# A change to a kernel

A Trainium2 kernel in Tile. Each change is traced through the code before it is run; then its result is given, and at the end why.

## The inputs

From the reference program:

~~~python
D_MODEL = 1024
BATCH = 1
SEQ = 512
DEPTH = 2
D_MIX = D_MODEL
CONV_W = D_MIX // 4
CONV_K = 31
POOL_W = D_MIX // 4
POOL_WINDOWS = (2, 4, 8, 16)
POOL_G = 4
POOL_GW = POOL_W // POOL_G
HEAD_DIM = 64
ATTN_W = D_MIX // 2
N_HEADS = ATTN_W // HEAD_DIM
IDX_HEADS = 4
IDX_DIM = 64
TOPK_MAX = 256
Q_BLOCK = 128
ROPE_THETA = 10000.0
PLE_DIM = 256
EPS = 1e-6
SPLITS = (CONV_W, CONV_W, CONV_W,
          POOL_W, POOL_W,
          ATTN_W, ATTN_W, ATTN_W, ATTN_W,
          IDX_HEADS * IDX_DIM, IDX_DIM, IDX_HEADS)
D_IN = 3 * CONV_W + 2 * POOL_W + 4 * ATTN_W + IDX_HEADS * IDX_DIM + IDX_DIM + IDX_HEADS
N_META = 16
H_A = 4
QK_NOPE = 128
QK_ROPE = 64
V_DIM = 128
Q_LORA = 256
KV_LORA = 128
H_B = 8
N_B = 64
RW = H_B * N_B
DECAY_LORA = 64
AAA_LORA = 64
GATE_LORA = 128
VRES_LORA = 32
RWKV_GN_EPS = 64e-5
MIX = H_A * V_DIM + RW
MLA_COLS = Q_LORA + KV_LORA + QK_ROPE
RWKV_COLS = 3 * RW + 2 * DECAY_LORA + 2 * AAA_LORA + GATE_LORA
IN_COLS = MLA_COLS + RWKV_COLS
def setup_inputs(seed=0):
    out = dict(first_inputs(seed))
    for name, value in second_inputs(seed + 1).items():
        if name != "x":
            out[name + "_2"] = value
    return out
def setup_inputs(seed=0):
    import zlib
    import numpy as np
    out = dict(_drawn_inputs(seed))
    spreads = {}
    factors = {'conv_dw_b': 4.052,
     'conv_ln_b': 8.0,
     'conv_pw_b': 4.11,
     'pool_b': 4.48,
     'mla_q_norm_2': 8.0,
     'mla_kv_norm_2': 4.697,
     'mla_out_norm_2': 6.317,
     'rwkv_w2_2': 4.129,
     'rwkv_k_k_2': 8.0,
     'rwkv_k_a_2': 4.715,
     'rwkv_gn_g_2': 8.0,
     'rwkv_gn_b_2': 8.0,
     'rwkv_v0_2': 3.174,
     'rwkv_v1_2': 2.749,
     'rwkv_v2_2': 2.78,
     'moe_b_group_2': 8.0,
     'moe_b_expert_2': 8.0}
    for name, (base, spread) in spreads.items():
        noise = np.random.default_rng([zlib.crc32(name.encode()), seed]).standard_normal(out[name].shape)
        drawn = base * np.exp(spread * noise) if base else spread * noise
        out[name] = __import__('jax').numpy.asarray(drawn.astype(out[name].dtype))
    for name, factor in factors.items():
        out[name] = (out[name] * factor).astype(out[name].dtype)
    return out
~~~

## The kernel

This version passes the check below. Parts that the changes do not touch are left out, as marked.

~~~python
import math
from contextlib import ExitStack
import numpy as np
import concourse.bass as bass
import concourse.tile as tile
from concourse import mybir
F32 = mybir.dt.float32
F32R = mybir.dt.float32r
I32 = mybir.dt.int32
AF = mybir.ActivationFunctionType
ALU = mybir.AluOpType
AX = mybir.AxisListType
PSUM = bass.MemoryType.PSUM
DRAM = bass.MemoryType.DRAM
D = 1024
S = 512
NM = 16
L2 = 528
HALF = 264
# ... lines 20 to 46 left out
ROWS = 576
TT = [(0, 16), (16, 128), (144, 128), (272, 128), (400, 128)]
# ... lines 49 to 51 left out
    for t, (t0, n) in enumerate(TT):
# ... lines 53 to 57 left out
def shape_constants2():
# ... lines 59 to 76 left out
    for lev in range(3, 6):
# ... lines 78 to 80 left out
        for d in range(2):
            T = low if (d == 0) == (lev < 5) else low.T
# ... lines 83 to 154 left out
class K:
    def __init__(self, tc, A, es):
        self.tc, self.nc, self.A = tc, tc.nc, A
        self.dr = es.enter_context(tc.tile_pool(name="dr", bufs=1, space=DRAM))
# ... lines 159 to 166 left out
    def t(self, tag, shape, bufs, dt=F32):
        self.n += 1
        return self.sb.tile(list(shape), dt, tag=tag, name=f"{tag}_{self.n}", bufs=bufs)
    def ps(self):
        self.n += 1
        return self.pp.tile([128, 512], F32, tag="ps", name=f"ps_{self.n}", bufs=self.nps)
# ... lines 173 to 175 left out
    def w8(self):
        return self.g_tile("w8", [128, 2304], self.NW)
# ... lines 178 to 181 left out
    def sm(self):
        return self.t("sm", [128, 8], 24)
# ... lines 184 to 201 left out
    def load_cols(self, w, c0, n, kt=8):
        t = self.w8()
        v = t[:, :kt * n].rearrange("p (k c) -> p k c", k=kt)
        self.nc.sync.dma_start(v, w[:, c0:c0 + n].rearrange("(k p) c -> p k c", p=128))
        return v
    def evac(self, out, ps, eng="v"):
# ... lines 208 to 256 left out
        ps = self.ps()
# ... lines 258 to 262 left out
        ps = self.ps()
# ... lines 264 to 277 left out
    def first_layer(self, l, h):
        nc, A = self.nc, self.A
# ... lines 280 to 290 left out
        def normed(t):
            nt = self.b4()
            nc.vector.scalar_tensor_tensor(nt, h[t], rs[:, t:t + 1], grow, op0=ALU.mult, op1=ALU.mult)
            return nt
# ... lines 295 to 298 left out
        ps = self.zT(wk, 0, nT, 68)
# ... lines 300 to 378 left out
        yT = [None] * 4 + [self.a() for _ in range(4)]
# ... lines 380 to 391 left out
        def dense():
# ... lines 393 to 410 left out
            for j in range(2):
# ... lines 412 to 426 left out
                for half in range(2):
                    r = slice(half * 64, half * 64 + 64)
                    sm = sums[(2, 4, 8, 16)[2 * j + half]]
# ... lines 430 to 462 left out
            cs = []
# ... lines 464 to 483 left out
        taps, fill = conv_taps(), dense()
        credit = 0.0
        for t in range(4):
            nk = (t + 1) * 128
            for hp in range(4):
                mx, nb, sm, rc = self.sm(), self.sm(), self.sm(), self.sm()
# ... lines 490 to 519 left out
                while credit > 0 and fill is not None:
                    c = next(fill, "end")
                    if c == "end":
                        fill = None
                    else:
                        credit -= c
        for _ in fill or ():
# ... lines 527 to 530 left out
        for j in (2, 3, 0, 1, 4, 5, 6, 7):
            nc.scalar.activation(yh[:, j], yT[j], AF.Copy)
            (nc.vector if j > 3 else nc.gpsimd).tensor_tensor(yl[:, j], yT[j], yh[:, j].bitcast(F32), op=ALU.subtract)
        for c in range(4):
            wt = self.split_cols(A["w_out"][l], c * 256, 256)
            cc = slice(c * 256, c * 256 + 256)
# ... lines 537 to 542 left out
        hT = self.transposed(lambda t: h[t])
# ... lines 544 to 546 left out
        for c in range(4):
            wt = self.split_cols(A["ple_gate_w"][l], c * 256, 256)
            for t in range(4):
                cc = slice(c * 256, c * 256 + 256)
# ... lines 551 to 553 left out
                for kk in range(8):
                    self.mm3(pg[:, :256], [x[:, kk, t * 128:(t + 1) * 128] for x in hT], [x[:, kk] for x in wt], kk == 0, kk == 7)
# ... lines 556 to 560 left out
    def psa(self, tag, bufs):
        self.n += 1
        return self.pp.tile([128, 512], F32, tag=tag, name=f"{tag}_{self.n}", bufs=bufs)
# ... lines 564 to 570 left out
    def first_block(self):
        nc = self.nc
        h = []
        for t in range(4):
            x = self.b4()
            nc.sync.dma_start(x, self.A["x"][t * 128:(t + 1) * 128])
            h.append(x)
        self.constants("const1", W1C, CONST1.shape[1])
        for l in range(2):
# ... lines 580 to 599 stand in the diff
        r = self.row_tile()
        self.nc.sync.dma_start(r[:, :n], src.to_broadcast([128, n]))
        return r
    def stats(self, q, x, n, st):
        nc = self.nc
        mean, sq, va, rs = [st[:n, i:i + 1] for i in range(2, 6)]
        nc.vector.tensor_scalar(mean, st[:n, 0:1], st[:n, 1:2], -1.0 / D, op0=ALU.add, op1=ALU.mult)
        nc.scalar.activation(q[:n], x[:n], AF.Square, bias=mean, accum_out=sq)
        nc.gpsimd.tensor_scalar(va, sq, 1.0 / D, 1e-5, op0=ALU.mult, op1=ALU.add)
        self.rsq(rs, va)
    def normed(self, q, x, n, st):
        self.nc.vector.tensor_scalar(q[:n], x[:n], st[:n, 2:3], st[:n, 5:6], op0=ALU.add, op1=ALU.mult)
    @staticmethod
    def staged(tiles, *stages):
        for i in range(len(tiles) + len(stages) - 1):
            for k, f in enumerate(stages):
                if 0 <= i - k < len(tiles):
                    f(tiles[i - k])
    def scaled(self, out, q, n, g, b, fast=False):
        nc = self.nc
        nc.vector.tensor_tensor(out[:n], q[:n], g[:n], op=ALU.mult)
# ... lines 621 to 627 stand in the diff
        hT, hs = self.hT_tiles(), self.rows_in_dram(0)
# ... lines 629 to 635 stand in the diff
            else:
                nc.sync.dma_start(x[:n], A["meta"])
                nc.scalar.activation(q[:n], x[:n], AF.Copy, accum_out=st[:n, 0:1])
            self.stats(q, x, n, st)
        def second(t):
            x, q, st = T[t]
            self.normed(q, x, TT[t][1], st)
            self.turned(q, t)
        def third(t):
            t0, n = TT[t]
            x, q, st = T[t]
            self.transposed2(hT, t)
            self.scaled(x, q, n, g, b)
            nc.sync.dma_start(hs[t0:t0 + n], x[:n])
        self.staged(range(5), first, second, third)
        return [hT[k // 2][:, k % 2] for k in range(8)], hs
    def rows_in_dram(self, j):
        return self.dr.tile([L2, D], F32, tag=f"hs{j}", name=f"hs{j}", bufs=1)
    def hT_tiles(self):
        return [self.gy() for _ in range(4)]
    def angles(self):
        nc = self.nc
        self.csd = self.dr.tile([2, 128, L2], F32, tag="csd", name="csd", bufs=1)
        pi = self.t("posi", [128, 512], 1, I32)
# ... lines 660 to 678 left out
        for j, x in enumerate((k, a)):
# ... lines 680 to 682 left out
    def turned(self, q, t):
        n = TT[t][1]
        self.tps[t] = [self.ps(), self.ps()]
        for i in range(8):
            self.nc.tensor.transpose(self.tps[t][i // 4][:, i % 4 * n:(i % 4 + 1) * n], q[:n, i * 128:(i + 1) * 128],
                                     self.c("ident")[:n, :n])
    def transposed2(self, hT, t):
        nc = self.nc
        t0, n = TT[t]
        for i in range(8):
            o, z = hT[i // 2][:, i % 2, t0:t0 + n], self.tps[t][i // 4][:, i % 4 * n:(i % 4 + 1) * n]
            if i % 2:
                nc.scalar.activation(o, z, AF.Identity, scale=self.pc("ng", i), bias=self.pc("nb", i))
            else:
                nc.vector.tensor_scalar(o, z, self.pc("ng", i), self.pc("nb", i), op0=ALU.mult, op1=ALU.add)
    def halves(self, lhs, rhs, m=128, start=True, stop=True, ps=None):
        ps = ps or [self.ps(), self.ps()]
        for k, (a, b) in enumerate(zip(lhs, rhs)):
# ... lines 701 to 704 left out
    def lnexp2(self, ps, scale, eps, out=None):
        nc = self.nc
        r = self.u()[:, :L2] if out is None else out
# ... lines 708 to 715 left out
    def proj_weights(self, l, tiles):
        wt = self.w8()[:, :2048].rearrange("p (j k c) -> p j k c", j=2, k=8)
        for j, i in enumerate(tiles):
            src = self.A["w_kpe"][l] if i == 3 else self.A["w_in_2"][l][:, (i * 128 if i < 3 else i * 128 - 64):][:, :128]
            self.nc.sync.dma_start(wt[:, j], src.rearrange("(k p) c -> p k c", p=128))
        return [wt[:, j] for j in range(len(tiles))]
    def proj_tile(self, w, hT):
        return self.halves([w[:, k] for k in range(8)], hT, ps=[self.sc(), self.sc()])
# ... lines 724 to 728 left out
    def shifted(self, i, w, hT):
        nc = self.nc
        ps = self.proj_tile(w, hT)
# ... lines 732 to 734 left out
        nc.vector.scalar_tensor_tensor(u[:, 1:], p[:, :-1], self.pc("mup", i), u[:, 1:], op0=ALU.mult, op1=ALU.add)
        nc.vector.scalar_tensor_tensor(u[:, :-1], p[:, 1:], self.pc("mun", i), u[:, :-1], op0=ALU.mult, op1=ALU.add)
# ... lines 737 to 743 stand in the diff
            for xs in ((i, 4 + i), (8 + i,)):
                if xs[0] in self.done:
                    continue
                ws = self.proj_weights(l, [4 + x for x in xs])
                for x, w in zip(xs, ws):
                    self.shifted(x, w, hT)
                    self.done.add(x)
                    yield 7.2
            if i == 1:
                for j in range(2):
                    ws = self.proj_weights(l, [2 * j, 2 * j + 1])
                    for x, w in enumerate(ws):
                        z = self.u()[:, :L2]
                        ps = self.proj_tile(w, hT)
                        self.both(z, ps)
                        nc.sync.dma_start(att[j, x], z)
# ... lines 760 to 766 stand in the diff
        w = self.u()[:, :L2]
        for x in range(2):
            xs = slice(x * HALF, (x + 1) * HALF)
            nc.vector.tensor_tensor(w[:, xs], ps[x][:, :HALF], sin[:, xs], op=ALU.mult)
        nc.gpsimd.tensor_tensor(o, z, cos, op=ALU.mult)
        nc.gpsimd.tensor_tensor(o, o, w, op=ALU.add)
    def rms_rows(self, tiles, gains, width):
        nc = self.nc
        sq = [self.u()[:, :L2] for _ in tiles]
# ... lines 776 to 780 left out
    def mla_inputs(self, l, att):
        nc, A = self.nc, self.A
# ... lines 783 to 786 left out
        for x, z in enumerate((cos, sin)):
# ... lines 788 to 791 left out
        yield 1.8
        self.rms_rows([ckv], [self.pc("kvn")], 128)
        yield 0.9
        wt = self.w8()
        uq = wt[:, :1536].rearrange("p (k c) -> p k c", k=2)
        nc.sync.dma_start(uq, A["w_uq"][l].rearrange("(k p) c -> p k c", p=128))
        self.qkd = self.dr.tile([4, 128, 2, L2], F32, tag="qkd", name=f"qkd_{l}", bufs=1)
        self.vd = self.dr.tile([L2, 512], F32, tag="vd", name=f"vd_{l}", bufs=1)
# ... lines 800 to 806 left out
        for j in range(2):
            z = up([uq[:, k, 512 + j * 128:640 + j * 128] for k in range(2)], cq, self.qpe[:, j])
            self.rope2(z, z, cos, sin)
            yield 3.0
# ... lines 811 to 820 left out
        for t, (t0, n) in enumerate(TT):
# ... lines 822 to 832 left out
    def mla(self, l, yd, last):
# ... lines 834 to 839 left out
        def scores(h, t):
            t0, n = TT[t]
# ... lines 842 to 849 left out
            sm, p = self.sm(), self.u()
# ... lines 851 to 862 left out
        def values(h, t, ps, o, p, dg):
            t0, n = TT[t]
# ... lines 865 to 883 left out
        for i, (h, t) in enumerate(units):
# ... lines 885 to 894 left out
            if i + 2 < len(units):
                ahead.append(scores(*units[i + 2]))
            values(h, t, *ahead.pop(0))
            yield 3.9
            if t < 4:
                continue
# ... lines 901 to 904 left out
            nc.sync.dma_start(yd[h], out)
            yield 1.0
# ... lines 907 to 921 left out
    def residual_values(self, l):
        nc, A = self.nc, self.A
        v1 = self.u()[:, :128].rearrange("p (k c) -> p k c", k=4)
        nc.sync.dma_start(v1, A["rwkv_v1"][l - 1].rearrange("(k p) c -> p k c", p=128))
        vl = self.big()
        self.v2, self.vlow = vl[:32, :512], vl[:32, 512:512 + L2]
        nc.sync.dma_start(self.v2, A["rwkv_v2"][l - 1])
        ps = [self.ps(), self.ps()]
        for i in range(4):
            vv = self.u()[:, :L2]
            nc.sync.dma_start(vv, self.rw[8 + i])
# ... lines 933 to 939 stand in the diff
        mup, mun = [self.pv2[:, P2[k]:P2[k] + 15] for k in ("mup", "mun")]
        nc.vector.tensor_tensor(self.mu0, mup, mun, op=ALU.add)
        nc.vector.tensor_scalar(self.mu0, self.mu0, -1.0, 1.0, op0=ALU.mult, op1=ALU.add)
        if l == 0:
            self.vfirst = self.dr.tile([4, 128, L2], F32, tag="vfirst", name="vfirst", bufs=1)
        first = (12, 0, 4, 8, 13, 14) if l == 0 else (12, 0, 4, 13, 8, 9, 10, 11, 14)
        low = [None] * 3
        self.side = self.dr.tile([5, 128, L2], F32, tag="side", name=f"side_{l}", bufs=1)
        self.done = set()
        for j in range(0, len(first), 2):
            for i, w in zip(first[j:j + 2], self.proj_weights(l, [4 + x for x in first[j:j + 2]])):
                u = self.shifted(i, w, hT)
# ... lines 952 to 959 left out
                    nc.sync.dma_start(self.side[4], u)
        self.v2 = self.vlow = None
# ... lines 962 to 971 stand in the diff
            while fill is not None and (n > 0 or all(x == "end" for x in state)):
                c = next(fill, "end")
                if c is None:
                    break
                if c == "end":
                    fill = None
                else:
                    n -= c
            for i, g in enumerate(pairs):
                if state[i] == "end":
                    continue
                if i and not self.RULES[state[i]](state[i - 1], state[i - 2] if i > 1 else "end"):
                    continue
                while not {i, 4 + i, 8 + i} <= self.done:
# ... lines 986 to 992 stand in the diff
             "invert": lambda a, b: a in ("double", "chain", "end") and b in ("chain", "end"),
             "double": lambda a, b: a in ("chain", "end") and b == "end",
             "chain": lambda a, b: True}
    PS = (4, 0)
    RATE = 3.8
    def rwkv_pair(self, l, i, low, v2, vlow, yd):
        nc, A = self.nc, self.A
        cs = slice(i * 128, (i + 1) * 128)
# ... lines 1001 to 1003 left out
        for j, k in enumerate(("rwkv_w2", "rwkv_a2")):
            for d in range(2):
                nc.sync.dma_start(wl[d * 64:d * 64 + 64, j, d], A[k][l][d * 64:d * 64 + 64, cs])
        rk = self.big()[:, :2 * L2].rearrange("p (j t) -> p j t", j=2)
        nc.sync.dma_start(rk, self.rw[i:i + 5:4].rearrange("j p t -> p j t"))
        R, Kk = rk[:, 0], rk[:, 1]
        vk = self.big()
# ... lines 1011 to 1016 left out
        else:
            vf, t = self.u()[:, :L2], self.u()[:, :L2]
            nc.sync.dma_start(vf, self.vfirst[i])
            ps = self.halves([v2[:, cs]], [vlow[:32]])
# ... lines 1021 to 1031 left out
        yield "go"
# ... lines 1033 to 1041 left out
        for d in range(2):
            x = self.big().rearrange("p (s n) -> p s n", s=2)
            kr.append(x)
            lw, P = x[:, 0], x[:, 1]
# ... lines 1046 to 1087 left out
        ps = self.halves([self.c("ones64")], [bonus])
        for x in range(2):
            xs = slice(x * HALF, (x + 1) * HALF)
# ... lines 1091 to 1094 left out
        ps, p8 = self.ps(), self.ps()
# ... lines 1096 to 1111 left out
        D, E = [self.t(x, [128, 2, 9, 8], 2) for x in ("d8", "e8")]
# ... lines 1113 to 1152 left out
        T, Sx = self.big(), self.big()
# ... lines 1154 to 1199 left out
        def products(g, left, right):
            ps = self.ps()
            for b in self.blocks(g):
                q, _, o = self.place(*b)
# ... lines 1204 to 1245 left out
        pc, py = self.ps(), self.ps()
# ... lines 1247 to 1249 left out
        for s in range(9):
# ... lines 1251 to 1253 left out
            with self.tc.high_priority(offset=self.AHEAD):
# ... lines 1255 to 1292 left out
                else:
                    nc.scalar.activation(UV[qs, s].rearrange("p d n -> p (d n)"), pu[qs, :256], AF.Copy, scale=-1.0)
                    for d, hh in four:
                        hs = slice(hh * 64, hh * 64 + 64)
                        nc.tensor.matmul(pH[hs, d * 64:d * 64 + 64], BT[d][:, s, hs], UV[:, s, d, hs], start=True, stop=True)
                    for hh in range(2):
                        hs = slice(hh * 64, hh * 64 + 64)
                        nc.vector.tensor_tensor(Hn[hs, :, hs], Hn[hs, :, hs], pH[hs].rearrange("p (d n) -> p d n", d=2), op=ALU.add)
            for hh in range(2):
                hs = slice(hh * 64, hh * 64 + 64)
                for d in range(2):
                    c = cc[d]
                    if c:
                        mm = [(UV[:, s, d, hs], GC[d][:, hh, s])]
                        if s:
                            mm.append((H[:, d, hs], kr[d][:, 1, c * 64:c * 64 + 64]))
                        for a, b in mm:
                            nc.tensor.matmul(py[hs, (c - 1) * 64:c * 64], a, b, start=s == 0, stop=s == 8 and b is mm[-1][1])
                if s == 8:
                    mm = [(UV[:, 0, 0, hs], GC[0][:, hh, 0, 48:]), (UV[:, 8, 1, hs], GC[1][:, hh, 8, 48:]),
                          (H[:, 1, hs], kr[1][:, 1, 48:64])]
                    for j, (a, b) in enumerate(mm):
                        nc.tensor.matmul(p0[hs], a, b, start=j == 0, stop=j == 2)
            if s < 8:
                H = Hn
                yield
# ... lines 1319 to 1321 left out
        yield
        ps = self.halves([self.c("ones64")], [y])
# ... lines 1324 to 1335 left out
        nc.sync.dma_start(wg, A["rwkv_g2"][l][:, cs])
        ps = self.halves([wg], [gate])
        out = self.y67()[:, 1] if i == 3 else y
        for x in range(2):
            xs = slice(x * HALF, (x + 1) * HALF)
            nc.vector.tensor_tensor(out[:, xs], ps[x][:, :HALF], y[:, xs], op=ALU.mult)
# ... lines 1342 to 1404 stand in the diff
        nc.sync.dma_start(br[:36, 0:1], A["moe_br"][l].rearrange("(c o) -> c o", o=1))
        g, b = self.row(A["ln1_g"][l:l + 1]), self.row(A["ln1_b"][l:l + 1])
        gain = self.pv2[:, P2["n1g"]:P2["n1g"] + 8]
        nc.gpsimd.tensor_tensor(wg, wr, gain[:, :, None].to_broadcast([128, 8, 36]), op=ALU.mult)
# ... lines 1409 to 1431 stand in the diff
            n = TT[t][1]
            q, st = T[t]
            self.normed(h[t], h[t], n, st)
# ... lines 1435 to 1439 left out
            self.turned(h[t], t)
        def third(t):
            t0, n = TT[t]
            hT = self.t("hTr", [128, 8, 128], 2)
            for g4 in range(2):
                self.evac(hT[:, 4 * g4:4 * g4 + 4, :n], self.tps[t][g4][:, :4 * n].rearrange("p (k c) -> p k c", k=4), "va"[g4])
            ps = self.ps()
            for k in range(8):
                nc.tensor.matmul(ps[:36, :n], wg[:, k], hT[:, k, :n], start=k == 0, stop=k == 7)
            lT = self.t("lgT", [36, 128], 2)
            nc.scalar.activation(lT[:, :n], ps[:36, :n], AF.Identity, bias=br[:36, 1:2])
            T[t] = ps, lT
        def fourth(t):
            n = TT[t][1]
            ps, lT = T[t]
            nc.tensor.transpose(ps[:n, 256:292], lT[:, :n], self.c("ident")[:36, :36])
            nc.vector.tensor_copy(lg[:n, t], ps[:n, 256:292])
# ... lines 1457 to 1463 stand in the diff
        return h, hd, lg
    def next_params(self, l):
        nc = self.nc
        self.pv2 = self.g_tile("pv2", [128, N_P2], 2)
        self.ph2 = self.g_tile("ph2", [128, N_P2], 2)
# ... lines 1469 to 1472 left out
    def moe(self, l, h, hd, lg, tiles, out=None):
        nc, tc, A = self.nc, self.tc, self.A
        zd = self.dr.tile([2 * L2, D], F32, tag="zd", name=f"zd_{l}", bufs=1)
# ... lines 1476 to 1492 left out
        nc.vector.tensor_reduce(gm, lg[:, :, :4], axis=AX.X, op=ALU.max)
        nc.vector.tensor_tensor(eq, lg[:, :, :4], bc(gm, 4), op=ALU.is_equal)
        gi = first_of(eq, io8, 4, "gi")
        nc.vector.tensor_tensor(ge, lg[:, :, :4], bc(gm, 4), op=ALU.subtract)
# ... lines 1497 to 1500 left out
        for t in range(5):
            nc.vector.tensor_tensor(el4[:, t], lg[:, t, 4:].rearrange("p (g e) -> p g e", g=4),
# ... lines 1503 to 1517 left out
        gt = self.t("gate", [128, 2, 5], 1)
# ... lines 1519 to 1540 left out
        T = slice(tiles[0], 5)
# ... lines 1542 to 1548 left out
        for k in range(2):
            nc.vector.tensor_tensor(ohr[:, k, T], OH[:, k, T], rank[:, T], op=ALU.mult)
        nc.vector.tensor_reduce(pf[:, :, T], ohr[:, :, T], axis=AX.X, op=ALU.add)
        for k in range(2):
            nc.vector.tensor_tensor(rk[:, k, T], self.c("iota64")[:, None].to_broadcast([128, nt, 64]),
                                    pf[:, k, T, None].to_broadcast([128, nt, 64]), op=ALU.is_equal)
        ps = self.ps()[:, :32].rearrange("p (c j) -> p c j", c=2)
        all_ = [(t, k) for t in tiles for k in range(2)]
        for q in range(2):
            for t, k in all_:
                n = TT[t][1]
                nc.tensor.matmul(ps[q * 64:q * 64 + 64], rk[:n, k, t], what[:n, k, t, :, q::2],
                                 start=(t, k) == all_[0], stop=(t, k) == all_[-1])
        idx = self.t("idx", [128, 16, 2], 1, I32)
        nc.vector.tensor_scalar(idx.rearrange("p j c -> p c j"), ps, float(NOROW), None, op0=ALU.add)
        for t in tiles:
            nc.scalar.activation(h[t][:TT[t][1]], h[t][:TT[t][1]], AF.Copy, scale=self.ALPHA)
        prev = []
        for j in range(16):
            x = self.rows()
            nc.vector.memset(x, 0.0)
            nc.gpsimd.indirect_dma_start(out=x, out_offset=None, in_=hd[:, :],
                                         in_offset=bass.IndirectOffsetOnAxis(ap=idx[:, j, 0:1], axis=0),
                                         bounds_check=L2 - 1, oob_is_err=False)
            xT = self.t("hTr", [128, 8, 128], 2)
            self.turn(xT, x)
            while len(self.weights) < 6 * j + 6:
                self.weights.append(self.load_w(*self.expert_weights(l)[len(self.weights)]))
            w1, w3, w2 = [self.weights[6 * j + 2 * k:6 * j + 2 * k + 2] for k in range(3)]
            y = self.expert_pair(xT, w1, w3, w2)
            ins = nc.gpsimd.indirect_dma_start(out=zd[:, :], out_offset=bass.IndirectOffsetOnAxis(ap=idx[:, j, 1:2], axis=0),
                                               in_=y, in_offset=None, bounds_check=2 * L2 - 1, oob_is_err=False)
            for p in prev:
                tc.declare_no_dep(ins.ins, p.ins, reason="other rows")
# ... lines 1583 to 1614 stand in the diff
        nc, tc, A = self.nc, self.tc, self.A
        ps = self.ps()
        for i, t in enumerate(tiles):
            m = TT[t][1]
            nc.tensor.matmul(ps[:, :32], self.c("ones")[:m], oh[:m, t], start=i == 0, stop=i == len(tiles) - 1)
        cnt, nb, pre = [self.t(x, [128, 32], 1) for x in ("cnt", "nb", "pre")]
        nc.vector.tensor_copy(cnt, ps[:, :32])
        nc.vector.tensor_scalar(nb, cnt, float(self.CAP), None, op0=ALU.is_gt)
        for th in range(self.CAP + 128, L2, 128):
            nc.vector.scalar_tensor_tensor(nb, cnt, float(th), nb, op0=ALU.is_gt, op1=ALU.add)
        nc.vector.tensor_tensor_scan(pre, self.c("ones")[:, :32], nb, 0.0, op0=ALU.mult, op1=ALU.add)
        more = self.t("more", [128, 4], 1)
        done = cnt
        nc.vector.tensor_scalar(done, pre, self.c("iotap"), None, op0=ALU.is_le)
        nc.vector.tensor_reduce(more[:, 0:1], done, axis=AX.X, op=ALU.add)
        nc.vector.tensor_copy(more[:, 3:4], pre[:, 31:32])
        nc.vector.tensor_tensor(done, done, pre, op=ALU.mult)
        nc.vector.tensor_reduce(more[:, 1:2], done, axis=AX.X, op=ALU.max)
        nc.vector.tensor_tensor(more[:, 1:2], self.c("iotap"), more[:, 1:2], op=ALU.subtract)
        nc.vector.tensor_scalar(more[:, 1:2], more[:, 1:2], 128.0, float(self.CAP), op0=ALU.mult, op1=ALU.add)
        nc.vector.tensor_copy(more[:, 2:3], more[:, 0:1])
        mi = self.t("morei", [128, 4], 1, I32)
        nc.vector.tensor_copy(mi, more)
        lst = self.dr.tile([self.EXTRA, 4], I32, tag="lst", name=f"lst_{l}", bufs=1)
        nc.sync.dma_start(lst, mi[:self.EXTRA])
        n = nc.values_load(mi[0:1, 3:4], min_val=0, max_val=self.EXTRA)
# ... lines 1641 to 1647 stand in the diff
            nc.sync.dma_start(codes, A["codes"])
            place = self.t("place", [128, 2, 5], 1, I32)
            T = slice(tiles[0], 5)
            for k in range(2):
                pl, ex = self.sm()[:, :5], self.sm()[:, :5]
                nc.vector.tensor_tensor(OH[:, k], OH[:, k], self.c("iota32")[:, None].to_broadcast([128, 5, 32]), op=ALU.mult)
                nc.vector.tensor_reduce(ex, OH[:, k], axis=AX.X, op=ALU.add)
                nc.vector.scalar_tensor_tensor(pl[:, T], pf[:, k, T], 32.0, ex[:, T], op0=ALU.mult, op1=ALU.add)
                nc.vector.tensor_copy(place[:, k, T], pl[:, T])
            prev = []
            for t in tiles:
                m = TT[t][1]
                for k in range(2):
# ... lines 1661 to 1665 left out
                    prev.append(ins)
            with tc.For_i(0, n, 1) as i:
                ent = self.t("ent", [1, 4], 1, I32)
                nc.sync.dma_start(ent, lst[bass.ds(i, 1)])
                e, r0, pe = [nc.values_load(ent[0:1, k:k + 1], min_val=0, max_val=m)
                             for k, m in ((0, 31), (1, ROWS - 128), (2, 31))]
                ix = self.t("ix", [128, 2], 1, I32)
# ... lines 1673 to 1675 left out
                nc.gpsimd.indirect_dma_start(out=x, out_offset=None, in_=hd[:, :],
                                             in_offset=bass.IndirectOffsetOnAxis(ap=ix[:, 0:1], axis=0),
                                             bounds_check=L2 - 1, oob_is_err=False)
                xT = self.t("hTr", [128, 8, 128], 2)
# ... lines 1680 to 1686 stand in the diff
                for ps, ww in ((p1, w[0]), (p3, w[1])):
                    for k in range(8):
                        nc.tensor.matmul(ps[:, :256], xT[:, k], ww[:, k], start=k == 0, stop=k == 7)
                aT = self.gated(p1, p3)
                y = self.t("my", [128, 1024], 2)
                for h in range(2):
                    ps = self.ps()
                    for k in range(2):
                        nc.tensor.matmul(ps, aT[:, k], w[2][:, k, h * 512:h * 512 + 512], start=k == 0, stop=k == 1)
                    self.evac(y[:, h * 512:h * 512 + 512], ps, "va"[h])
                nc.gpsimd.indirect_dma_start(out=zd[:, :], out_offset=bass.IndirectOffsetOnAxis(ap=ix[:, 1:2], axis=0),
                                             in_=y, in_offset=None, bounds_check=2 * L2 - 1, oob_is_err=False)
    def gated(self, p1, p3):
        nc = self.nc
        a = self.t("mh", [128, 256], 2)
# ... lines 1702 to 1704 left out
        ps = self.ps()
        for k in range(2):
            nc.tensor.transpose(ps[:, k * 128:(k + 1) * 128], a[:, k * 128:(k + 1) * 128], self.c("ident"))
        aT = self.t("mhT", [128, 2, 128], 2)
        self.evac(aT, ps[:, :256].rearrange("p (k c) -> p k c", k=2), "a")
        return aT
    def turn(self, xT, x):
        for g in range(2):
            ps = self.ps()
            for k in range(4):
                self.nc.tensor.transpose(ps[:, k * 128:(k + 1) * 128], x[:, (4 * g + k) * 128:(4 * g + k + 1) * 128],
# ... lines 1716 to 1740 stand in the diff
        for n in range(2):
# ... lines 1742 to 1748 stand in the diff
def host_arrays(x):
    a = {"const1": CONST1, "const2": CONST2}
# ... lines 1751 to 1771 left out
    a["w_in_2"], a["w_out_2"] = w, x["w_out_2"]
# ... lines 1773 to 1775 left out
def program(tc, A, out):
    nc = tc.nc
    with ExitStack() as es:
        k = K(tc, A, es)
        with ExitStack() as e1:
            k.pool(e1, "b1", 3, 0)
            h1 = k.first_block()
            fin = k.dr.tile([S, D], F32, tag="fin", name="fin", bufs=1)
            for t in range(4):
                nc.sync.dma_start(fin[t * 128:(t + 1) * 128], h1[t])
        k.g2 = es.enter_context(tc.tile_pool(name="g2", bufs=1))
        k.constants("const2", W2C, CONST2.shape[1])
        with ExitStack() as e2:
            k.pool(e2, "b2", 8, 0)
            h1 = []
            for t in range(4):
                x = k.b4()
                nc.sync.dma_start(x, fin[t * 128:(t + 1) * 128])
                h1.append(x)
            k.next_params(0)
            hT, hs = k.embed(h1)
            k.angles()
        for l in range(2):
            last = l == 1
            tiles = list(range(1 if last else 0, 5))
            with ExitStack() as e2:
# ... lines 1802 to 1812 stand in the diff
def kernel(**inputs):
    import concourse.bacc as bacc
    from concourse.bass_utils import run_bass_kernel_spmd
    arrays = host_arrays({k: np.asarray(v) for k, v in inputs.items()})
    nc = bacc.Bacc("TRN2", target_bir_lowering=False, num_devices=1)
    A, given = {}, {}
    for name, a in arrays.items():
        A[name] = nc.dram_tensor(f"in_{name}_dram", a.shape, mybir.dt.from_np(a.dtype), kind="ExternalInput").ap()
        given[f"in_{name}_dram"] = a
    out = nc.dram_tensor("out_0_dram", (S, D), F32, kind="ExternalOutput").ap()
# ... lines 1823 to 1825 left out
    return r.results[0]["out_0_dram"].reshape(1, S, D)
~~~

## The check

Each version is built for the chip and then run in the instruction-level simulator with its race detector on. The run must end, and the outputs must be finite and agree with the reference within bounds. A version can fail by a data race, a semaphore race, a deadlock, NaN or inf, wrong values, a read of memory that it has not written, or a refusal by the build. The simulator fills memory that was never written with NaN and refuses most reads of bytes that still belong to an earlier tile. Tile gives a tile its slot at its first write; tiles of one tag take their slots in the order in which the code first writes them, while other ready work may be reordered; a deadlock over slots is found when the kernel is built.

## Change 1, to the kernel above

~~~diff
--- before.py
+++ after.py
@@ -580,20 +580,20 @@
             h = self.first_layer(l, h)
         return h
     NW = 3
-    NU, NBIG = (12, 12), 21
-    nu = 11
+    NU, NBIG = (10, 10), 22
+    nu = 3
     AHEAD = 300
     def u(self):
         return self.t("u", [128, 576], self.nu)
     def big(self):
-        return self.t("big", [128, 1152], self.NBIG)
+        return self.g_tile("big", [128, 1152], self.NBIG)
     def gy(self):
         return self.g_tile("gy", [128, 2, L2], 4)
     def g_tile(self, tag, shape, bufs, dt=F32):
         self.n += 1
         return self.g2.tile(list(shape), dt, tag=tag, name=f"{tag}_{self.n}", bufs=bufs)
-    def h_tile(self):
-        return self.t("h", [128, 1024], 5)
+    def wide(self):
+        return self.big()[:, :D]
     def row_tile(self):
         return self.t("row", [128, 1024], 2)
     def row(self, src, n=1024):
@@ -621,7 +621,7 @@
         (nc.vector if fast else nc.gpsimd).tensor_tensor(out[:n], out[:n], b[:n], op=ALU.add)
     def embed(self, h1):
         nc, A = self.nc, self.A
-        fg = self.t("fg", [128, D], 1)
+        fg = self.wide()
         nc.sync.dma_start(fg, A["final_norm_g"].to_broadcast([128, D]))
         rs = self.rms_rstd(h1, 1e-6)
         g, b = self.row(A["emb_g"]), self.row(A["emb_b"])
@@ -629,7 +629,7 @@
         T = {}
         def first(t):
             t0, n = TT[t]
-            x, q, st = T[t] = self.t("h", [128, 1024], 4), self.t("q", [128, 1024], 4), self.sm()
+            x, q, st = T[t] = self.wide(), self.wide(), self.sm()
             nc.vector.memset(st[:, :2], 0.0)
             if t:
                 nc.vector.scalar_tensor_tensor(x, h1[t - 1], rs[:, t - 1:t], fg, op0=ALU.mult, op1=ALU.mult, accum_out=st[:, 0:1])
@@ -737,7 +737,7 @@
         if i < 12:
             nc.sync.dma_start(self.rw[i], u)
         return u
-    def fill(self, l, hT, hs, yd, od, tiles):
+    def fill(self, l, hT, hs, yd, tiles):
         nc = self.nc
         att = self.dr.tile([2, 2, 128, L2], F32, tag="att", name=f"att_{l}", bufs=1)
         for i in range(1, 4):
@@ -760,7 +760,7 @@
                         yield 7.2
         yield from self.mla_inputs(l, att)
         yield from self.mla(l, yd, 0 not in tiles)
-        yield from self.out_parts(l, hs, yd, od, tiles)
+        yield from self.out_parts(l, hs, yd, tiles)
     def rope2(self, z, o, cos, sin):
         nc = self.nc
         ps = self.halves([self.c("swap")], [z])
@@ -933,7 +933,7 @@
             self.halves([v1[:, i]], [vv], m=32, ps=ps, start=i == 0, stop=i == 3)
         for x in range(2):
             nc.vector.tensor_copy(self.vlow[:, x * HALF:(x + 1) * HALF], ps[x][:32, :HALF])
-    def mixers(self, l, hT, hs, yd, od, tiles):
+    def mixers(self, l, hT, hs, yd, tiles):
         nc = self.nc
         self.rw = self.dr.tile([12, 128, L2], F32, tag="rw", name=f"rw_{l}", bufs=1)
         self.mu0 = self.t("mu0", [128, 15], 1)
@@ -962,10 +962,9 @@
         if l:
             self.residual_values(l)
         pairs = [self.rwkv_pair(l, i, low, self.v2, self.vlow, yd) for i in range(4)]
-        fill = self.fill(l, hT, hs, yd, od, tiles)
-        self.ended = 0
+        fill = self.fill(l, hT, hs, yd, tiles)
         self.last2 = None
-        state = ["wait"] * 4
+        state = self.state = ["wait"] * 4
         n = 0.0
         while fill is not None or any(x != "end" for x in state):
             n += self.RATE
@@ -986,7 +985,6 @@
                     n -= next(fill)
                 r = next(g, "end")
                 state[i] = r or ("go" if state[i] == "wait" else state[i])
-            self.ended = next((i for i, x in enumerate(state) if x != "end"), 4)
     ORDER = ("wait", "go", "invert", "double", "chain", "end")
     RULES = {"wait": lambda a, b: a in ("invert", "double", "chain", "end") and b in ("chain", "end"),
              "go": lambda a, b: True,
@@ -1342,63 +1340,47 @@
         if i < 3:
             nc.sync.dma_start(yd[4 + i], out)
     ALPHA = 4.0 ** 0.25
-    MORE = 1
-    def out_parts(self, l, hs, yd, od, tiles):
-        nc = self.nc
-        while self.ended < 3:
+    EARLY = 8
+    def out_parts(self, l, hs, yd, tiles):
+        nc = self.nc
+        while self.state[3] not in ("chain", "end"):
             yield None
         y = [self.gy() for _ in range(3)] + [self.y67()]
         self.yT = [y[j // 2][:, j % 2] for j in range(8)]
         for j in range(7):
             nc.sync.dma_start(self.yT[j], yd[j])
-        self.wo = [self.load_cols(self.A["w_out_2"][l], c * 256, 256) for c in range(2)]
-        wo = [[w[:, k] for k in range(8)] for w in self.wo]
-        for c in range(2, 4):
+        wo = self.wo = []
+        for c in range(4):
+            if c < 2:
+                w = self.load_cols(self.A["w_out_2"][l], c * 256, 256)
+                wo.append([w[:, k] for k in range(8)])
+                continue
             wo.append([])
             for x in range(2):
-                v = self.big()[:, :1024].rearrange("p (k c) -> p k c", k=4)
+                v = self.wide().rearrange("p (k c) -> p k c", k=4)
                 nc.sync.dma_start(v, self.A["w_out_2"][l][x * 512:x * 512 + 512, c * 256:c * 256 + 256]
                                   .rearrange("(k p) c -> p k c", p=128))
                 wo[c] += [v[:, k] for k in range(4)]
-        self.parts = []
-        more = self.MORE
+        self.h = [None] * 5
         for t in tiles:
-            if self.ended == 4:
-                more -= 1
-                if more < 0:
-                    break
             t0, n = TT[t]
+            h = self.h[t] = self.wide()
+            nc.sync.dma_start(h[:n], hs[t0:t0 + n])
             for c in range(4):
-                x = self.u()[:, :256]
-                nc.sync.dma_start(x[:n], hs[t0:t0 + n, c * 256:c * 256 + 256])
-                ps = self.ps()
+                ps, cs = self.ps(), slice(c * 256, c * 256 + 256)
                 for k in range(7):
                     nc.tensor.matmul(ps[:n, :256], self.yT[k][:, t0:t0 + n], wo[c][k], start=k == 0, stop=k == 6)
-                nc.vector.scalar_tensor_tensor(x[:n], x[:n], self.ALPHA, ps[:n, :256], op0=ALU.mult, op1=ALU.add)
-                nc.sync.dma_start(od[t0:t0 + n, c * 256:c * 256 + 256], x[:n])
+                nc.vector.scalar_tensor_tensor(h[:n, cs], h[:n, cs], self.ALPHA, ps[:n, :256], op0=ALU.mult, op1=ALU.add)
                 yield 3.1
-            self.parts.append(t)
+        self.nw = 0
+        self.weights = [self.load_w(*x) for x in self.expert_weights(l)[:self.EARLY]]
     def y67(self):
         if self.last2 is None:
             self.last2 = self.gy()
         return self.last2
-    def out_rest(self, l, hs, yd, od, tiles):
+    def out_rest(self, l, tiles):
         nc, A = self.nc, self.A
-        h = [self.h_tile() if t in tiles else None for t in range(5)]
-        w7 = [self.t("mh", [128, 256], 2) for _ in range(2)]
-        for c in range(2):
-            nc.sync.dma_start(w7[c], A["w_out_2"][l][896:, 512 + c * 256:768 + c * 256])
-        wo = [[w[:, k] for k in range(8)] for w in self.wo]
-        if len(self.parts) < len(tiles):
-            for c in range(2, 4):
-                w = self.t("w8m", [128, 2048], self.W8M)[:, :1792].rearrange("p (k c) -> p k c", k=7)
-                nc.sync.dma_start(w, A["w_out_2"][l][:896, c * 256:c * 256 + 256].rearrange("(k p) c -> p k c", p=128))
-                wo.append([w[:, k] for k in range(7)] + [w7[c - 2]])
-        else:
-            wo += [[w7[c - 2]] * 8 for c in range(2, 4)]
-        for t in tiles:
-            t0, n = TT[t]
-            nc.sync.dma_start(h[t][:n], (od if t in self.parts else hs)[t0:t0 + n])
+        h, wo = self.h, self.wo
         wr, wg = self.t("wr", [128, 8, 36], 1), self.t("wrg", [128, 8, 36], 1)
         nc.sync.dma_start(wr, A["moe_wr"][l].rearrange("(k p) c -> p k c", p=128))
         br = self.t("br", [128, 2], 1)
@@ -1409,23 +1391,19 @@
         lg = self.t("lg", [128, 5, 36], 1)
         nc.gpsimd.memset(lg, 0.0)
         hd = self.dr.tile([L2, D], F32, tag="hd", name=f"hd_{l}", bufs=1)
-        self.nw = 2
-        self.weights = [self.load_w(*x) for x in self.expert_weights(l)[:self.W8M + 3]]
         P, T = {}, {}
         def part(t):
             t0, n = TT[t]
             P[t] = [self.ps(), self.ps()]
-            ks = range(7 if t in self.parts else 0, 8)
             for c in range(4):
-                for k in ks:
-                    nc.tensor.matmul(P[t][c // 2][:n, c % 2 * 256:c % 2 * 256 + 256], self.yT[k][:, t0:t0 + n], wo[c][k],
-                                     start=k == ks[0], stop=k == 7)
+                nc.tensor.matmul(P[t][c // 2][:n, c % 2 * 256:c % 2 * 256 + 256], self.yT[7][:, t0:t0 + n], wo[c][7],
+                                 start=True, stop=True)
         def first(t):
             n = TT[t][1]
             T[t] = q, st = self.t("my", [128, 1024], 2), self.sm()
             for x in range(2):
                 xs = slice(x * 512, x * 512 + 512)
-                nc.vector.scalar_tensor_tensor(h[t][:n, xs], h[t][:n, xs], 1.0 if t in self.parts else self.ALPHA, P[t][x][:n],
+                nc.vector.scalar_tensor_tensor(h[t][:n, xs], h[t][:n, xs], 1.0, P[t][x][:n],
                                                op0=ALU.mult, op1=ALU.add, accum_out=st[:n, x:x + 1])
             self.stats(q, h[t], n, st)
         def second(t):
@@ -1457,7 +1435,7 @@
         def fifth(t):
             t0, n = TT[t]
             self.scaled(h[t], h[t], n, g, b)
-            nc.gpsimd.dma_start(hd[t0:t0 + n], h[t][:n])
+            nc.sync.dma_start(hd[t0:t0 + n], h[t][:n])
         self.staged(tiles, part, first, second, third, fourth, fifth)
         if tiles[0]:
             nc.sync.dma_start(hd[:NM], h[1][:NM])
@@ -1583,32 +1561,34 @@
             prev.append(ins)
         self.overflow(l, oh, OH, pf, hd, zd, tiles)
         g, b = self.row(A["ln2_g"][l:l + 1]), self.row(A["ln2_b"][l:l + 1])
-        zv = zd.rearrange("(t k) d -> t (k d)", k=2)
+        zv = zd.rearrange("(t k) d -> t k d", k=2)
         if out is None:
             hT, hs = self.hT_tiles(), self.rows_in_dram(1)
             self.next_params(l + 1)
         T = {}
         def first(t):
             t0, n = TT[t]
-            T[t] = z, st = self.t("w8m", [128, 2048], self.W8M), self.sm()
-            nc.sync.dma_start(z[:n], zv[t0:t0 + n])
+            T[t] = z, st = [self.wide() for _ in range(2)], self.sm()
             nc.vector.memset(st[:, :2], 0.0)
             for k in range(2):
-                nc.vector.scalar_tensor_tensor(h[t][:n], z[:n, k * D:(k + 1) * D], gt[:n, k, t:t + 1], h[t][:n],
+                nc.sync.dma_start(z[k][:n], zv[t0:t0 + n, k])
+                nc.vector.scalar_tensor_tensor(h[t][:n], z[k][:n], gt[:n, k, t:t + 1], h[t][:n],
                                                op0=ALU.mult, op1=ALU.add, **(dict(accum_out=st[:n, 0:1]) if k else {}))
-            self.stats(z[:, :D], h[t], n, st)
+            self.stats(z[0], h[t], n, st)
         def second(t):
             z, st = T[t]
-            self.normed(z[:, :D], h[t], TT[t][1], st)
+            self.normed(h[t], h[t], TT[t][1], st)
             if out is None:
-                self.turned(z[:, :D], t)
+                self.turned(h[t], t)
         def third(t):
             t0, n = TT[t]
             if out is None:
                 self.transposed2(hT, t)
-            self.scaled(h[t], T[t][0][:, :D], n, g, b, t == 4)
+        def fourth(t):
+            t0, n = TT[t]
+            self.scaled(h[t], h[t], n, g, b, t == 4 and out is not None)
             nc.sync.dma_start(hs[t0:t0 + n] if out is None else out[t0 - NM:t0 - NM + n], h[t][:n])
-        self.staged(tiles, first, second, third)
+        self.staged(tiles, first, second, third, fourth)
         if out is None:
             return [hT[k // 2][:, k % 2] for k in range(8)], hs
     def overflow(self, l, oh, OH, pf, hd, zd, tiles):
@@ -1641,7 +1621,7 @@
         tab = self.dr.tile([ROWS * 32, 2], I32, tag="tab", name=f"tab_{l}", bufs=1)
         tv = tab.rearrange("(r c) two -> c r two", c=32)
         with tc.If(n > 0):
-            none = self.t("w8m", [128, 2048], self.W8M)[:, :ROWS // 2].bitcast(I32)
+            none = self.w8()[:, :ROWS // 2].bitcast(I32)
             nc.vector.memset(none, NOROW)
             nc.sync.dma_start(tab.rearrange("(p c) two -> p (c two)", p=128), none)
             codes = self.t("codes", [128, 20], 1, I32)
@@ -1680,7 +1660,7 @@
                 self.turn(xT, x)
                 w = []
                 for k, kt in (("moe_w1", 8), ("moe_w3", 8), ("moe_w2", 2)):
-                    t = self.t("w8m", [128, 2048], self.W8M).rearrange("p (k c) -> p k c", k=kt)
+                    t = self.w8()[:, :2048].rearrange("p (k c) -> p k c", k=kt)
                     nc.sync.dma_start(t, A[k][l, bass.ds(e, 1)].rearrange("o (k p) c -> p (o k) c", p=128))
                     w.append(t)
                 p1, p3 = self.ps(), self.ps()
@@ -1716,25 +1696,33 @@
                                          self.c("ident"))
             self.evac(xT[:, 4 * g:4 * g + 4], ps.rearrange("p (k c) -> p k c", k=4), "va"[g])
     nw = 0
-    W8M = 11
+    W8M = 1
     def rows(self):
         return self.gy().rearrange("p a b -> p (a b)")[:, :1024]
     def expert_weights(self, l):
         return [(self.A[k][l, 2 * j + q], kt) for j in range(16) for k, kt in (("moe_w1", 8), ("moe_w3", 8), ("moe_w2", 2))
                 for q in range(2)]
     def load_w(self, src, kt):
+        nb = self.NBIG // 2 - 3
+        i = self.nw % (nb + self.W8M + 3)
         self.nw += 1
-        t = self.w8()[:, :2048] if self.nw % (self.W8M + 3) < 3 else self.t("w8m", [128, 2048], self.W8M)
+        if i < nb:
+            h = kt // 2
+            v = [self.wide().rearrange("p (k c) -> p k c", k=h) for _ in range(2)]
+            for x in range(2):
+                self.nc.sync.dma_start(v[x], src[x * 128 * h:(x + 1) * 128 * h].rearrange("(k p) c -> p k c", p=128))
+            return [v[k // h][:, k % h] for k in range(kt)]
+        t = self.t("w8m", [128, 2048], self.W8M) if i < nb + self.W8M else self.w8()[:, :2048]
         v = t.rearrange("p (k c) -> p k c", k=kt)
         self.nc.sync.dma_start(v, src.rearrange("(k p) c -> p k c", p=128))
-        return v
+        return [v[:, k] for k in range(kt)]
     def expert_pair(self, xT, w1, w3, w2):
         nc = self.nc
         p1, p3 = self.ps(), self.ps()
         for k in range(8):
             for ps, w in ((p1, w1), (p3, w3)):
                 for q in range(2):
-                    nc.tensor.matmul(ps[q * 64:q * 64 + 64, :256], xT[:, k, q * 64:q * 64 + 64], w[q][:, k],
+                    nc.tensor.matmul(ps[q * 64:q * 64 + 64, :256], xT[:, k, q * 64:q * 64 + 64], w[q][k],
                                      start=k == 0, stop=k == 7)
         aT = self.gated(p1, p3)
         y = self.t("my", [128, 1024], 2)
@@ -1742,7 +1730,7 @@
             ps = self.ps()
             for k in range(2):
                 for q in range(2):
-                    nc.tensor.matmul(ps[q * 64:q * 64 + 64], aT[:, k, q * 64:q * 64 + 64], w2[q][:, k, n * 512:n * 512 + 512],
+                    nc.tensor.matmul(ps[q * 64:q * 64 + 64], aT[:, k, q * 64:q * 64 + 64], w2[q][k][:, n * 512:n * 512 + 512],
                                      start=k == 0, stop=k == 1)
             self.evac(y[:, n * 512:n * 512 + 512], ps, "va"[n])
         return y
@@ -1802,11 +1790,10 @@
                 k.pool(e2, f"a{l}", *k.PS)
                 k.nu = k.NU[l]
                 yd = k.dr.tile([8, 128, L2], F32, tag="yd", name=f"yd_{l}", bufs=1)
-                od = k.dr.tile([L2, D], F32, tag="od", name=f"od_{l}", bufs=1)
-                k.mixers(l, hT, hs, yd, od, tiles)
+                k.mixers(l, hT, hs, yd, tiles)
             with ExitStack() as e2:
                 k.pool(e2, f"m{l}", 8, 0)
-                h, hd, lg = k.out_rest(l, hs, yd, od, tiles)
+                h, hd, lg = k.out_rest(l, tiles)
                 r = k.moe(l, h, hd, lg, tiles, out if last else None)
                 if not last:
                     hT, hs = r
~~~

### Trace

1. Hunks in order.
 - `NU` goes from 12 to 10, `NBIG` from 21 to 22, and the early `nu` from 11 to 3. Tag "big" moves from the phase pool to `g2`. `h_tile` goes and `wide()` (a big, 1024 columns) arrives.
 - `embed`: `fg`, `x`, `q` become wide tiles.
 - `fill`, `mixers`: `od` and `ended` go; `self.state` is published.
 - `out_parts`: waits on pair 3's state, holds `h` and, for columns 2 and 3, two halves of `wo` each in big, does every tile, then prefetches 8 weights.
 - `out_rest`: only k=7 remains; `hd` is written from the sync queue.
 - `moe` tail: `z` is two wide tiles, `normed` is in place, a fourth stage is added.
 - `overflow`: `w8m` becomes `w8`.
 - `load_w`: rotation of 8 big pairs, 1 `w8m`, 3 `w8`; returns lists.
 - `program`: arguments follow.

2. Space. In the mixers, before: 21×4608 + 12×2304 = 124416 bytes. After: 22×4608 + 10×2304 = 124416. The sums are equal. In the MoE phase, before: `h` 5×4096 + `w8m` 11×8192 = 110592. After: 101376 + 8192 = 109568, which is smaller. In `embed`, before: 9×4096 + 11×2304 = 62208. After: 101376 + 3×2304 = 108288. The other parts of that phase are partly left out, so no total can be formed; the mixers carry 124416 beside the same `g2` tags.

3. `embed` slots. One `fg`, five `x` and five `q` are 11 of 22 big. No wait for a big slot arises. `angles` may use `u` with three slots; its lines are left out.

4. Does `h` outlive its pool? `self.h[t] = self.wide()` goes through `g_tile`, hence `g2`, which closes at the end of `program`. The `wo` tiles sit in `g2` too (w8 and big). Prefetch 0 to 7 satisfies `i < nb` with nb = 22//2 − 3 = 8, so nothing lands in the closing pool "a{l}". That closes.

5. Shapes in `load_w`. With kt=8, h=4: a wide tile is viewed as [128,4,256], and the source rows are 0:512 and 512:1024; `v[k // 4][:, k % 4]` is [128,256]. With kt=2, h=1: [128,1,1024], source rows 0:128 and 128:256. The uses `w[q][k]` and `w2[q][k][:, n*512:...]` match. In the `w8` branch `[:, :2048]` gives kt × c = 2048. Correct.

6. Big slots around the prefetch, layer 0: four `wo` halves, five `h`, and 8×2 = 16 weight halves are 25, above 22. Do they block each other? The x=0 halves of `wo` serve k 0 to 3 and are free after the last part, leaving 23. The x=1 halves are free after `part` reads `wo[c][7]`. `part` needs `yT[7]`, `ps` and no new big. After it 5 + 16 = 21 remain. So the last weight DMA waits for `part`, and `part` does not wait for it. The circle would close only if pair 3 first wrote a big tile after the prefetch in code order. The printed chain loop and its tail allocate `ps` tiles, and `T, Sx` come before; lines 1247-1249, 1251-1253, 1255-1292, 1319-1321 and 1324-1335 are left out.

7. MoE rotation. At j=0, 8 weights are present and 6 are used. At j=1, weights 8 to 11 go to `w8m` and three `w8`; the `wo` w8 tiles are free by then. At j=2, weights 12 to 17 take the big slots that pair 0 released. At the last, 96 weights are 8 full turns. Live big is at most 21 of 22.

8. `overflow`. `none` takes one `w8` and is read by one DMA; the loop then holds three `w8` at once, with three slots. All expert weights were read before it. `ROWS // 2` = 288 columns, and 576×32×2/128 = 288. This fits.

9. MoE tail. `zv[t0:t0+n, k]` is rows 2t+k of `zd`, the same values as before. `z[0]` is read for k=0, then overwritten by Square in `stats`; Tile orders it. `turned(h[t])` reads the normalised `h` before `fourth` scales it in place; Tile orders that write after the transposes. `hT` gets its gain in `transposed2`. Values agree.

10. `part`: each c writes its own 256 columns with `start=True, stop=True`. Two starts share a bank, and the Trainium skill's page on PSUM states that `first_mm` clears bits of the bank and not data. Neither group is accumulated afterwards, so the values stay. The k 0 to 6 share is already in `h` with ALPHA applied, so the scalar 1.0 is right. `h[t]` rows come from `hs`, written by the previous phase.

11. `hd` moves to the sync queue, and the later gather is on gpsimd. The Trainium skill says queue placement orders nothing between DMAs; Tile's tracked dependency on the `hd` tile puts in the semaphore.

12. Who writes `yd[6]` before `self.yT[6]` loads it? Before, `ended < 3` made pairs 0 to 2 finish first. Now the condition is only that state[3] is "chain" or "end". To leave "double", pair 3 needs `a in ("chain", "end") and b == "end"`: pair 1 is over, but pair 2 may still be in "chain". `yd[6]` is written at pair 2's end. If `fill` arrived in that window, the load would be traced before its writer.

13. When does `fill` arrive? RATE is 3.8 a round. For layer 0: nine projections at 7.2 are 64.8, four more are 28.8, `mla_inputs` roughly 20, and 20 units at 3.9 plus 4 are 82; about 195, or 51 rounds. For layer 1: six projections 43, 28.8, 20, 66; about 158, or 41 rounds. A chain takes about ten rounds (eight yields in the loop, one or more after). Pair 2 enters its chain only after pair 0 ended, about two chains plus the earlier stages, so its end is likely near round 30 to 35. The yields of go, invert and double are left out, so the order is not decided by the printed lines; the counts favour arrival after pair 2's end.

14. Weighing. Slots, shapes, space and values close. The riskiest new access is the load of `yd[6]`, closed not by a rule but by the fill's length before `out_parts`. Next is the big ring when the prefetch precedes pair 3's end; 20 parts × 3.1 = 62, some 16 rounds, put the prefetch past a ten-round chain unless `n` had built up. The forecast is a pass with a real remainder on the `yd[6]` read.

Verdict before the run: it passes the check (chance of passing: 62 in 100).

### Result

The version produced NaN or inf.

~~~text
NonfiniteError: yd_0_6963 has 67584 nan elements, 100%
~~~

## Trying a fix

Step 12 found it: `yd_0` is layer 0's `yd`, and 67584 = 128 × 528 is one slab, `yd[6]`. The load must follow pair 2's end. That wait lets `n` build up, raising step 6's ring risk, so the prefetch must follow pair 3's end.

~~~diff
--- before.py
+++ after.py
@@ -1344,5 +1344,5 @@
     def out_parts(self, l, hs, yd, tiles):
         nc = self.nc
-        while self.state[3] not in ("chain", "end"):
+        while self.state[3] not in ("chain", "end") or self.state[2] != "end":
             yield None
         y = [self.gy() for _ in range(3)] + [self.y67()]
@@ -1374,4 +1374,6 @@
                 yield 3.1
         self.nw = 0
+        while self.state[3] != "end":
+            yield None
         self.weights = [self.load_w(*x) for x in self.expert_weights(l)[:self.EARLY]]
     def y67(self):
~~~

Pair 2's state becomes "end" only after its `yd[6]` store is traced, and the rules put pairs 0 and 1 earlier, so all seven loads have writers. The second wait ends because the round loop resumes `fill` once every state is "end". The four `wo` halves and five `h` tiles still share 22 big slots with pair 3, whose tail is partly left out; a slot deadlock there is the main remaining risk. Chance of passing: 80 in 100.

The patched version passed the check.

The run confirms the wait on pair 2: the NaN read is gone, though the patched version was not run on a chip. The message names no slab, so "one slab, `yd[6]`" is read from the code. The wait on pair 3 is more than this fault needs; it puts the prefetch behind pair 3's chain in code order. The "must follow pair 3's end" is unproven and guards against a guess at left-out lines.

## Why change 1 failed

The rule that decides is in the code: `"double": lambda a, b: a in ("chain", "end") and b == "end"` lets pair 3 enter its chain with pair 2 unfinished. Before the change `while self.ended < 3` protected the loads.

Tile orders accesses as the code issues them: the read does not wait for a write that is traced after it; that write waits for the read. The NaN fill is the checker's; a chip would load stale DRAM bytes and compute wrong results (not run).

The trace in hindsight. Step 12 found the place: pair 2 "may still be in "chain"" and the load "would be traced before its writer". Step 13 then let it go with "the counts favour arrival after pair 2's end". That leaned on a "roughly 20" for `mla_inputs`, whose yields are only partly printed, and on uncounted yields of the pairs. The result, with `yd[6]` as the slab that the code points to, shows layer 0 arriving before pair 2's end. So step 13's "near round 30 to 35" for that end was too early: without `mla_inputs` the fill it counted is still 64.8 + 28.8 + 82 = 175.6, some 46 rounds at 3.8.

What should have settled it is the guard itself. It exists for an early `fill`. If `fill` waits there at all, it is released by pair 3 entering its chain, whether or not pair 2 has ended. Step 14's word "closed" for the fill's length was false; it was an estimate. Its "Slots, shapes, space and values close" also said too much: the values failed at this read, step 2 formed no total for `embed`, and step 6 left the big ring open on left-out lines.

Step 14's second worry, the big ring (4 + 5 + 16 = 25 against 22), is settled for the failing version's order: a deadlock over slots is found when the kernel is built, and this version was built and run up to the NaN. The patched version has the same tiles but traces the prefetch only after pair 3's end. Its pass shows that this order works, not that the wait was needed.

To carry over. When a change replaces a wait for finished producers with a test on another coroutine's stage, read from the stage rules which producers that stage guarantees, and compare them with every slab loaded next. An estimate of how many rounds pass is no substitute for the guard.
